# A change to a kernel

A Trainium2 kernel in raw Bass. Each change is traced through the code before it is run; then its result is given, and at the end why.

## The inputs

From the reference program:

~~~python
D_MODEL = 1024
BATCH = 1
SEQ = 1024
DEPTH = 1
DEC_BATCH = 8
DEC_SEQ = 4
PAST_LEN = 512
PAGE_SIZE = 128
ATT_HEADS = 4
QK_DIM = D_MODEL // (4 * ATT_HEADS)
QK2 = 2 * QK_DIM
V_DIM = 2 * QK_DIM
Q_W = ATT_HEADS * QK2
ATT_W = ATT_HEADS * V_DIM
POOL_WINDOWS = (2, 4, 8, 16)
POOL_GROUPS = len(POOL_WINDOWS)
POOL_GW = D_MODEL // (2 * POOL_GROUPS)
POOL_W = POOL_GROUPS * POOL_GW
POOL_PAD = max(POOL_WINDOWS) - 1
MIX_W = ATT_W + POOL_W
IN_W = 2 * Q_W + ATT_W + POOL_W
REL_BUCKETS = 32
REL_MAX_DIST = 128
Q_BLOCK = 128
PEER_HEADS = 8
PEER_KEYS = 128
PEER_EXPERTS = PEER_KEYS * PEER_KEYS
PEER_QDIM = 256
PEER_HALF = PEER_QDIM // 2
PEER_TOPK = 16
PEER_BLOCK = 128
PLE_DIM = 256
NEG_INF = -1e30
EPS = 1e-6
kernel_name = 'hymba_diffattn_pool_peer_decode_step'
~~~

The reference program's inputs, by name, type and shape:

~~~text
x_prompt: float32 [1, 1024, 1024]
x_sample: float32 [8, 4, 1024]
cache_k: float32 [1, 40, 128, 4, 128]
cache_v: float32 [1, 40, 128, 4, 128]
page_table: int32 [8, 4]
state_pool: float32 [1, 8, 15, 512]
p_prompt: float32 [1, 1, 1024, 256]
p_sample: float32 [1, 8, 4, 256]
norm_attn_g: float32 [1, 1024]
w_in: float32 [1, 1024, 2048]
lambda_q1: float32 [1, 64]
lambda_k1: float32 [1, 64]
lambda_q2: float32 [1, 64]
lambda_k2: float32 [1, 64]
subln_g: float32 [1, 128]
rel_bias: float32 [32, 4]
pool_w: float32 [1, 4, 128, 128]
pool_scale: float32 [1, 512]
w_out: float32 [1, 1024, 1024]
norm_ffn_g: float32 [1, 1024]
peer_wq: float32 [1, 1024, 2048]
peer_keys: float32 [1, 8, 2, 128, 128]
peer_u: float32 [1, 16384, 1024]
peer_v: float32 [1, 16384, 1024]
norm_pl_g: float32 [1, 1024]
w_pl: float32 [1, 256, 1024]
w_pl_gate: float32 [1, 1024, 1024]
final_norm_g: float32 [1024]
~~~

## The kernel

This version passes the check below. Parts that the changes do not touch are left out, as marked.

~~~python
from collections import namedtuple
from contextlib import ExitStack
import numpy as np
import concourse.bass as bass
from concourse import mybir
D = 1024
T = 128
SEQ = 1024
NT = SEQ // T
DB, DS = 8, 4
NS = DB * DS
PAST, PAGE = 512, 128
NPG = PAST // PAGE
H = 4
QK = 64
HV = 128
W4 = 512
WINDOWS = (2, 4, 8, 16)
PAD = 15
KD = D // 128
BUCKETS, MAX_DIST = 32, 128
PH, NK, TOPK = 8, 128, 16
# ... lines 23 to 34 left out
SG = PH // COPIES
N0 = NT * PH
NN = N0 + SG
SPAN = (NT - 1) * T
STRIP = 1536
NEAR = 2 * T
STRIP0, STRIPW = SPAN - T, 512
PAGES = 8
# ... lines 43 to 62 stand in the diff
OLD_KEYS = 65
# ... lines 64 to 76 stand in the diff
    if W <= 512:
        chunks = [(0, W)]
        scores = [[b + 3 + 2 * h] for h in range(H)]
    else:
        cut = min(512, W - NEAR)
        chunks = [(0, cut), (cut, W)]
        scores = [[b + 3 + 3 * h, b + 4 + 3 * h] for h in range(H)]
    keys = [s[-1] + 2 for s in scores]
    weights = [s[-1] + 3 for s in scores]
    end = weights[-1]
    if t == EARLY:
        load = load_s1 = W_IN_FREE
    else:
        load, load_s1 = (ATT[t - 1].weights[h] + 1 for h in (H - 2, H - 1))
    return Attention(load, load_s1, b, b + 1, b + 2, chunks, scores, keys, weights, weights, (end + 1, end + 2), end + 3,
# ... lines 92 to 112 left out
def front_and_experts(nc, x, xs, cache_k, cache_v, page_table, state, p_t, norm_attn_g, w_in,
# ... lines 114 to 129 left out
    with ExitStack() as whole:
# ... lines 131 to 134 left out
        def cut(flat, at, *shape):
            n = int(np.prod(shape))
            v = flat[:, at:at + n]
            if len(shape) == 2:
                return v.rearrange("p (a b) -> p a b", b=shape[1])
            if len(shape) == 3:
                return v.rearrange("p (a b c) -> p a b c", b=shape[1], c=shape[2])
            return v
        big = sb("big", [T, 16384])
        ring = sb("ring", [T, 16384])
        front = sb("front", [T, 12560])
        ident = sb("ident", [T, T])
        xn_next = sb("xn_next", [T, D])
        g_ffn = sb("g_ffn", [T, D])
        xnT = sb("xnT", [T, KD, T])
# ... lines 150 to 152 left out
        xn_cur = sb("xn_cur", [T, D])
# ... lines 154 to 157 left out
        fold = sb("fold", [T, NS])
# ... lines 159 to 177 left out
        NS2, RT2, R2 = 3, 4, 5
        NS3, RT3, R3 = 6, 7, 8
        NTOP, EREC = 10, 12
        big_a, ring_a, fr = big[:, :], ring[:, :], front[:, :]
# ... lines 182 to 188 stand in the diff
        wst = [cut(fr, i * 2048, KD * 256) for i in range(2)]
        xt = [cut(fr, 4096 + i * D, D) for i in range(2)]
# ... lines 191 to 197 stand in the diff
        biasw = cut(fr, 11264, H, NEAR)
        st = cut(fr, 12288, 64)
        far = cut(fr, 12352, H)
        psc = cut(fr, 12356, H)
        g_sub = cut(fr, 12360, 1)
        g_attn = cut(fr, 12361, KD)
        half = cut(fr, 12369, 2)
# ... lines 205 to 209 left out
        XSS, XRT, XR = 0, 2, 4
        LAMS, LAME, NLAM = 6, 8, 10
# ... lines 212 to 215 left out
        def attention_bufs(t):
# ... lines 217 to 230 left out
            a, at = fr, 4096
# ... lines 232 to 241 left out
        B = [attention_bufs(t) for t in range(NT)]
# ... lines 243 to 279 left out
        A0, A1, S0, S1, WK, TA, TB, RT = range(8)
        names = ("sum0", "sum1", "score0", "score1", "work", "turn0", "turn1", "route")
        own = [whole.enter_context(nc.psum_tensor(names[i], [T, 512], f32)) for i in range(WK, RT + 1)]
        bank = [sc[:, i, :] for i in range(4)] + [o[:, :] for o in own]
        ready = [sem(f"{n}_ready") for n in names]
        free = [sem(f"{n}_free") for n in names]
        uses = [{} for _ in names]
        fills_of = [0 for _ in names]
        def opens(b, key, fills=1):
            assert key not in uses[b], key
            fills_of[b] += fills
            uses[b][key] = (len(uses[b]) + 1, fills_of[b])
            return uses[b][key][0]
        def filled(b, key):
            return uses[b][key][1]
# ... lines 295 to 301 stand in the diff
        const_in = sem("const_in")
        late_in = sem("late_in")
        gain_ready = sem("gain_ready")
        strip_out = [sem(f"strip_out{i}") for i in range(H)]
        bias_in = sem("bias_in")
        lam_sum = sem("lam_sum")
        lam_exp = sem("lam_exp")
        page_idx = sem("page_idx")
        keys_in = sem("keys_in")
        wq_in = [sem(f"wq_in{i}") for i in range(2)]
# ... lines 312 to 314 left out
        x_in = [sem(f"x_in{i}") for i in range(2)]
        x_sq = sem("x_sq")
        x_root = sem("x_root")
        x_norm = sem("x_norm")
# ... lines 319 to 381 left out
        COLUMNS = {0: 0, 1: 1, 2: 3, 3: 2}
# ... lines 383 to 396 left out
        def _(pe):
            for b in range(len(bank)):
                pe.sem_inc(free[b], 1)
            def turn_x(t, src, P=T):
                for c, b in enumerate((TA, TB)):
                    pe.wait_ge(free[b], opens(b, ("x", t)))
                    for k in range(4):
# ... lines 404 to 423 stand in the diff
                    pe.wait_ge(free[b], opens(b, ("project", t, o)))
                    for c in (TA, TB):
                        pe.wait_ge(free[c], emptied(c, ("x", t)))
                at = COLUMNS[o] * W4
                for k in range(4 * part, 4 * part + 4):
                    mm = pe.matmul(bank[b], xTp[t % 2][:, k, :], w_in_sb[:, k, at:at + W4],
# ... lines 430 to 432 left out
            def project_samples(part):
                if part == 0:
                    pe.wait_ge(free[S0], opens(S0, ("project", NT), QUADS))
                    for c in (TA, TB):
                        pe.wait_ge(free[c], emptied(c, ("x", NT)))
                for k in range(4 * part, 4 * part + 4):
                    for o in range(4):
                        at = COLUMNS[o] * W4
                        mm = pe.matmul(bank[S0][o * NS:(o + 1) * NS, :], xTp[0][:, k, 0:NS], w_in_sb[:, k, at:at + W4],
                                       start=(k == 0), stop=(k == KD - 1))
                        if k == KD - 1:
                            mm.then_inc(ready[S0], 1)
# ... lines 445 to 448 left out
            def turn_qk(t):
                if t < EARLY:
                    for o in range(2):
                        b = project_bank(t, o)
                        pe.wait_ge(free[b], emptied(b, ("project", t, o)))
                else:
                    pe.wait_ge(att_in, 16 * 4 * (t - EARLY + 1))
                pe.wait_ge(free[TA], opens(TA, ("q", t)))
                turn_heads(TA, B[t].q)
                pe.wait_ge(free[TB], opens(TB, ("k", t)))
                turn_heads(TB, B[t].k)
            def turn_old_keys():
                pe.wait_ge(old_k_in, 16 * 2)
                pe.wait_ge(free[TA], opens(TA, ("old k", 0)))
                turn_heads(TA, old_k[0])
                pe.wait_ge(free[TB], opens(TB, ("old k", 1)))
                turn_heads(TB, old_k[1])
            def band(t):
                a, w = B[t], band_bank(t)
                if t < EARLY:
                    b = project_bank(t, 2)
                    pe.wait_ge(free[b], emptied(b, ("project", t, 2)))
# ... lines 471 to 473 left out
                pe.wait_ge(free[w], opens(w, ("band", t)))
# ... lines 475 to 488 left out
            def scores(t, h, c):
# ... lines 490 to 502 left out
            def weights(t, h):
# ... lines 504 to 513 left out
            def values(t, h):
                a = B[t]
                if h == 0:
                    pe.wait_ge(free[WK], opens(WK, ("values", t)))
                    if t < EARLY:
                        b = project_bank(t, 3)
                        pe.wait_ge(free[b], emptied(b, ("project", t, 3)))
                    else:
                        pe.wait_ge(vals_in, 16 * NT // 2)
                for c0, b in ((0, TA), (4, TB)):
                    if c0 <= t:
                        pe.wait_ge(free[b], emptied(b, ("weights", t, h)))
# ... lines 526 to 532 left out
            def turn_out(t):
                pe.wait_ge(o_norm, t + 1)
                pe.wait_ge(free[TA], opens(TA, ("heads", t)))
                turn_heads(TA, B[t].avs)
            def out(t, c):
                a = B[t]
                b = (S0, S1)[c]
                if c == 0:
                    pe.wait_ge(w_out_in, 16 * KD if t < EARLY else 16 * 2 * KD)
                    w = band_bank(t)
                    pe.wait_ge(free[w], emptied(w, ("pool", t)))
                    pe.wait_ge(free[TA], emptied(TA, ("heads", t)))
                pe.wait_ge(free[b], opens(b, ("out", t, c)))
# ... lines 546 to 549 left out
            def front_step(s):
                for t in range(NT):
# ... lines 552 to 560 left out
                    for h in range(H):
                        for c, at in enumerate(a.scores[h]):
                            if s == at:
                                scores(t, h, c)
                    for c in range(2):
                        if s == a.out[c]:
                            out(t, c)
# ... lines 568 to 579 stand in the diff
                if s == SAMPLE_TURN:
                    pe.wait_ge(xs_scaled, 1)
                    turn_x(NT, xt[0], NS)
                for part in range(2):
                    if s == SAMPLE_PROJECT + part:
                        project_samples(part)
                for t in range(NT):
                    for h in range(H):
                        if s == ATT[t].weights[h]:
                            weights(t, h)
                for t in range(NT):
                    for h in range(H):
                        if s == ATT[t].values[h]:
                            values(t, h)
# ... lines 594 to 597 left out
            def turn_sample_heads():
                pe.wait_ge(c_in, 16 * 9)
                pe.wait_ge(free[TA], opens(TA, "sample q"))
                turn_heads(TA, q_s, NS)
                pe.wait_ge(free[TB], opens(TB, "sample k"))
                turn_heads(TB, k_s, NS)
            def sample_bias():
                pe.wait_ge(bias_rep, 1)
                pe.wait_ge(free[S0], opens(S0, "sample bias"))
# ... lines 607 to 611 left out
                mm.then_inc(ready[S0], 1)
            def sample_band():
                pe.wait_ge(free[WK], opens(WK, "sample band"))
# ... lines 615 to 620 left out
            def sample_pool():
                pe.wait_ge(free[WK], emptied(WK, "sample band"))
                pe.wait_ge(free[WK], opens(WK, "sample pool"))
# ... lines 624 to 627 left out
            def page_turn(i):
                b = (TA, TB)[i % 2]
                pe.wait_ge(page_in[i % PAGES], 16 * (i // PAGES + 1))
                pe.wait_ge(free[b], opens(b, ("page", i)))
                turn_heads(b, pages[i % PAGES])
            def page_scores(i):
                if i == 0:
                    pe.wait_ge(free[TA], emptied(TA, "sample q"))
# ... lines 636 to 640 left out
                to = by_row(bank[(S0, S1)[pg // 2]][:, (pg % 2) * 256:(pg % 2 + 1) * 256])
# ... lines 642 to 645 left out
            def new_scores():
                pe.wait_ge(free[TB], emptied(TB, "sample k"))
                pe.wait_ge(free[WK], opens(WK, "new scores"))
                to = by_row(bank[WK][0:NS, 0:256])
# ... lines 650 to 808 left out
            def turn_x2(i):
                pe.wait_ge(x2_sq, i + 1)
                for c, b in enumerate((TA, TB)):
                    pe.wait_ge(free[b], opens(b, ("x2", i)))
# ... lines 813 to 816 left out
            def embed(i, c):
                if c == 0:
                    pe.wait_ge(p_in, 16 * (i + 1))
                pe.wait_ge(free[WK], opens(WK, ("embed", i, c)))
# ... lines 821 to 824 left out
            def gate_part(i, c, part):
                b = (S0, S1)[c]
                if part == 0:
                    pe.wait_ge(free[b], opens(b, ("gate", i)))
                    for e in (TA, TB):
                        pe.wait_ge(free[e], emptied(e, ("x2", i)))
# ... lines 831 to 848 left out
            def fold_keys(j):
                if j == 0:
                    pe.wait_ge(keys_in, 16 * 2)
                hp = 2 * FOLD_HEADS[j // 2] + j % 2
                pe.wait_ge(wq_in[j % 2], 16 * (j // 2 + 1))
                for c, b in enumerate((A0, A1)):
# ... lines 855 to 861 stand in the diff
            pe.wait_ge(x_in[0], 16)
            turn_x(0, xt[0])
            pe.wait_ge(gain_ready, 1)
            for h in range(H):
                b = (S0, S1)[h % 2]
                pe.wait_ge(free[b], opens(b, ("strip", h)))
                pe.matmul(bank[b], bias_l[0:BUCKETS + 1, h, :], onehot[0:BUCKETS + 1, :], start=True, stop=True
                          ).then_inc(ready[b], 1)
            for s in range(-LEAD, 0):
                if ROUTE_0 <= s < ROUTE_0 + 3:
                    route(s - ROUTE_0)
# ... lines 873 to 893 left out
        def _(act):
# ... lines 895 to 910 left out
            def keep_fold(j):
                i, at = j // 2, (j % 2) * NK
                if j >= 4 and j % 2 == 0:
                    act.wait_ge(stage_out[i % 2], 16 * (i // 2))
                act.wait_ge(ready[A0], filled(A0, ("fold", j)))
                act.activation(stage[i % 2][:, 0:4, at:at + NK], bank[A0].rearrange("p (a b) -> p a b", a=4), ACT.Copy
                               ).then_inc(free[A0], 1)
            def x_root_of(t, P=T):
                act.wait_ge(x_sq, t + 1)
                c = XRT + t % 2
                act.activation(st[0:P, c:c + 1], st[0:P, XSS + t % 2:XSS + t % 2 + 1], ACT.Sqrt).then_inc(x_root, 1)
            def keep(t, o):
                b = project_bank(t, o)
# ... lines 924 to 927 left out
                if t == EARLY and o == 0:
                    act.wait_ge(ready[S1], filled(S1, ("out", EARLY - 1, 1)))
                    act.wait_ge(x1_out, 16 * 2 * EARLY)
# ... lines 931 to 937 stand in the diff
                if t > EARLY:
                    act.wait_ge(ready[S1], filled(S1, ("scores", t - 1, H - 1, len(ATT[t - 1].chunks) - 1)))
                act.wait_ge(ready[TA], filled(TA, ("q", t)))
# ... lines 941 to 944 left out
            def keep_old_keys():
                act.wait_ge(ready[S0], filled(S0, ("project", NT)))
                for k, b in enumerate((TA, TB)):
                    act.wait_ge(ready[b], filled(b, ("old k", k)))
                    act.activation(B[EARLY].kT[:, :, k * T:(k + 1) * T], bank[b].rearrange("p (a b) -> p a b", a=H),
                                   ACT.Copy).then_inc(free[b], 1)
            def keep_band(t):
# ... lines 952 to 955 left out
                act.activation(B[t].dT, bank[w], ACT.Copy).then_inc(free[w], 1)
            def far_scores(t, h):
                W = ATT[t].chunks[0][1]
                if h >= 2:
                    for b in (TA, TB):
                        act.wait_ge(ready[b], filled(b, ("weights", t, h - 2)))
                else:
                    act.wait_ge(ready[WK], filled(WK, ("pool", t)))
                for e, b in enumerate((S0, S1)):
                    act.wait_ge(ready[b], filled(b, ("scores", t, h, 0)))
                    act.activation(B[t].S[h % 2][:, e, 0:W], bank[b][:, 0:W], ACT.Identity, bias=far[:, h:h + 1],
                                   scale=SCALE).then_inc(free[b], 1)
            def exps(t, h):
                W = (t + 1) * T
                act.wait_ge(s_max, (t * H + h + 1) * 2)
                for e in range(2):
                    col = 2 * (h % 2) + e
                    rows = B[t].S[h % 2][:, e, 0:W]
                    act.activation(rows, rows, ACT.Exp, bias=st[:, NMAX + col:NMAX + col + 1],
                                   accum_out=st[:, LSUM + col:LSUM + col + 1]).then_inc(s_exp, 1)
            def keep_weights(t, h):
# ... lines 977 to 980 left out
                act.wait_ge(ready[TA], filled(TA, ("weights", t, h)))
                act.activation(a.xT[:, 0:n, :], bank[TA][:, 0:n * T].rearrange("p (a b) -> p a b", a=n), ACT.Copy
                               ).then_inc(free[TA], 1)
                if t >= 4:
                    n = t - 3
                    act.wait_ge(ready[TB], filled(TB, ("weights", t, h)))
                    act.activation(at_high[:, 0:n, :], bank[TB][:, 0:n * T].rearrange("p (a b) -> p a b", a=n), ACT.Copy
                                   ).then_inc(free[TB], 1)
            def keep_values(t):
                act.wait_ge(ready[WK], filled(WK, ("values", t)))
# ... lines 991 to 996 left out
            def heads_root(t, P=T):
                act.wait_ge(o_sq, t + 1)
                act.activation(st[0:P, ORT:ORT + H], st[0:P, OSS:OSS + H], ACT.Sqrt).then_inc(o_root, 1)
            def front_step(s):
# ... lines 1001 to 1006 left out
                for t in range(NT):
                    a = ATT[t]
                    for h in range(H):
                        at = a.scores[h]
                        if len(at) == 2 and s == at[0]:
                            if near_part(t, 0)[1] >= near_part(t, 0)[2]:
                                far_scores(t, h)
                        if s == late(at[-1]):
                            exps(t, h)
                for t in range(NT):
                    if s == late(turn_x_slot(t)):
# ... lines 1018 to 1024 stand in the diff
                if s == OLD_KEYS:
                    keep_old_keys()
                for t in range(NT):
                    a = ATT[t]
                    for h in range(H):
                        if s == a.weights[h]:
                            keep_weights(t, h)
                    if s == a.values[H - 1]:
# ... lines 1033 to 1052 left out
            def sample_exps():
                for g in range(2):
                    act.wait_ge(sx_ready, g + 1)
                    act.activation(s_row[:, g, :], s_row[:, g, :], ACT.Exp, bias=st[:, SMX + g:SMX + g + 1],
                                   accum_out=st[:, SSUM + g:SSUM + g + 1]).then_inc(sx_exp, 1)
# ... lines 1058 to 1065 left out
            def keep_rows(g):
                b = (S0, S1)[g]
                act.wait_ge(ready[b], filled(b, ("sample values", g)))
# ... lines 1069 to 1097 left out
            def keep_turned(t):
                if t >= 1:
                    act.wait_ge(ready[RT], filled(RT, t * PH - 1))
# ... lines 1101 to 1110 left out
            def weigh(n, pair):
                at = slice(2 * pair, 2 * pair + 2)
                act.wait_ge(dots_done, n * TOPK + 2 * pair + 2)
                act.activation(hgelu[:, n % 2, at], hdot[:, n % 2, at], ACT.Gelu).then_inc(gelu_done, 1)
# ... lines 1115 to 1120 left out
            def gate_step(i, step):
# ... lines 1122 to 1124 left out
                if step == 10:
                    act.wait_ge(r2_ready, i + 1)
                    for c, b in enumerate((S0, S1)):
                        act.wait_ge(ready[S1], filled(S1, ("gate", i)))
                        act.wait_ge(ready[b], filled(b, ("gate", i)))
                        act.activation(sig[:, c, :], bank[b], ACT.Sigmoid, scale=gst[:, R2:R2 + 1]).then_inc(free[b], 1)
# ... lines 1131 to 1147 stand in the diff
            for n in range(NN):
                t, h = n // PH, n % PH
                for pair in range(PAIRS):
                    s = n * PAIRS + pair
# ... lines 1152 to 1165 left out
        def _(dve):
# ... lines 1167 to 1173 left out
            def constants():
                dve.wait_ge(const_in, 16 * CONSTS)
                for a in range(2):
                    dve.tensor_tensor_reduce(lam_in[:, 2 * a, :], lam_in[:, 2 * a, :], lam_in[:, 2 * a + 1, :],
                                             1.0, 0.0, ALU.mult, ALU.add, st[:, LAMS + a:LAMS + a + 1]
                                             ).then_inc(lam_sum, 1)
                dve.tensor_scalar(g_sub, g_sub, 1.0 - LAM_INIT, None, ALU.mult)
# ... lines 1181 to 1190 stand in the diff
                    dve.wait_ge(stage_out[i % 2], 16 * (i // 2))
                dve.wait_ge(ready[A1], filled(A1, ("fold", j)))
                dve.tensor_copy(stage[i % 2][:, 4:8, at:at + NK], bank[A1].rearrange("p (a b) -> p a b", a=4)
                                ).then_inc(free[A1], 1)
            def mean_eps(cols, width):
                dve.drain()
                return dve.tensor_scalar(cols, cols, 1.0 / width, EPS, ALU.mult, ALU.add)
            def x_stats(t, P=T):
                c = XSS + t % 2
                dve.wait_ge(x_in[t % 2], 16 * (t // 2 + 1))
                dve.tensor_tensor_reduce(junk_x[0:P, :], xt[t % 2][0:P, :], xt[t % 2][0:P, :], 1.0, 0.0,
                                         ALU.mult, ALU.add, st[0:P, c:c + 1])
                mean_eps(st[0:P, c:c + 1], D).then_inc(x_sq, 1)
            def x_turned(t, P=T):
                if t >= 2:
                    b = project_bank(t - 2, 3)
                    dve.wait_ge(ready[b], filled(b, ("project", t - 2, 3)))
                for c, b in enumerate((TA, TB)):
                    dve.wait_ge(ready[b], filled(b, ("x", t)))
                    dve.tensor_tensor(xTp[t % 2][:, 4 * c:4 * c + 4, 0:P],
                                      bank[b][:, 0:4 * P].rearrange("p (a b) -> p a b", a=4),
                                      g_attn[:, 4 * c:4 * c + 4].unsqueeze(2).to_broadcast([T, 4, P]),
                                      ALU.mult).then_inc(free[b], 1)
            def x_factor(t, P=T):
# ... lines 1215 to 1220 stand in the diff
                    dve.wait_ge(qkuv_out[o], 16 * stored(o, NT - 1))
                    ins = dve.tensor_copy(kept[o][0:NS, :], bank[S0][o * NS:(o + 1) * NS, :])
                    ins.then_inc(free[S0], 1) if o == 3 else None
                dve.drain()
                dve.sem_inc(s_kept, 1)
            def near_scores(t, h, c):
                a = B[t]
                W = (t + 1) * T
                lo, near, hi = near_part(t, c)
                if h >= 2:
                    dve.wait_ge(ready[TA], filled(TA, ("weights", t, h - 2)))
                    if t >= 4:
                        dve.wait_ge(ready[TB], filled(TB, ("weights", t, h - 2)))
                elif t == 1:
                    dve.wait_ge(ready[TA], filled(TA, ("weights", 0, h + 2)))
                elif t >= EARLY:
                    dve.wait_ge(free[WK], emptied(WK, ("pool", t)))
                if t == 0 and h == 0:
                    dve.wait_ge(bias_in, 16)
                for e, b in enumerate((S0, S1)):
                    dve.wait_ge(ready[b], filled(b, ("scores", t, h, c)))
# ... lines 1242 to 1245 left out
                    at = near - (t - 1) * T
# ... lines 1247 to 1249 left out
            def largest(t, h):
                chunks = ATT[t].chunks
                if len(chunks) == 2 and near_part(t, 0)[1] >= near_part(t, 0)[2]:
                    for b in (S0, S1):
                        dve.wait_ge(free[b], emptied(b, ("scores", t, h, 0)))
# ... lines 1255 to 1259 left out
            def combine(t, h):
# ... lines 1261 to 1265 left out
                if h == 0 and t >= 2:
                    dve.wait_ge(free[WK], emptied(WK, ("values", t - 2)))
# ... lines 1268 to 1273 left out
                dve.scalar_tensor_tensor(out=S[:, 0, 0:W], in0=S[:, 1, 0:W], scalar=st[:, KAPPA:KAPPA + 1],
                                         in1=S[:, 0, 0:W], op0=ALU.mult, op1=ALU.add).then_inc(a_ready, 1)
            def pooled(t):
                w = band_bank(t)
                if t > EARLY:
                    dve.wait_ge(ready[S1], filled(S1, ("out", t - 1, 1)))
# ... lines 1280 to 1284 left out
                dve.tensor_tensor(B[t].xT[:, H:2 * H, :], bank[w].rearrange("p (a b) -> p a b", a=H),
                                  psc.unsqueeze(2).to_broadcast([T, H, T]), ALU.mult).then_inc(free[w], 1)
            def heads_sum(t, sq, avs, P=T):
# ... lines 1288 to 1290 left out
                mean_eps(st[0:P, OSS:OSS + H], HV).then_inc(o_sq, 1)
            def heads_norm(t, avs, P=T):
# ... lines 1293 to 1296 left out
                dve.tensor_tensor(av, av, st[0:P, OREC:OREC + H].unsqueeze(2).to_broadcast([P, H, HV]),
                                  ALU.mult).then_inc(o_norm, 1)
            def heads_turned(t, xT, P=T):
                dve.wait_ge(ready[TA], filled(TA, ("heads", t)))
                dve.tensor_scalar(xT[:, 0:H, :], bank[TA][:, 0:H * P].rearrange("p (a b) -> p a b", a=H),
                                  g_sub, None, ALU.mult).then_inc(free[TA], 1)
            def add_out(t, c):
# ... lines 1304 to 1306 left out
                dve.tensor_tensor(B[t].xr[c], bank[b], B[t].xr[c], ALU.add).then_inc(free[b], 1)
                dve.drain()
                dve.sem_inc(x1_ready, 1)
            def front_step(s):
# ... lines 1311 to 1315 left out
                for t in range(NT):
# ... lines 1317 to 1319 left out
                    if s == late(a.heads):
                        heads_turned(t, B[t].xT)
                    for h in range(H):
                        for c, at in enumerate(a.scores[h]):
                            if s == late(at) and near_part(t, c)[1] < near_part(t, c)[2]:
                                near_scores(t, h, c)
                        if s == late(a.scores[h][-1]):
# ... lines 1327 to 1330 left out
                for t in range(NT):
                    at = turn_x_slot(t)
                    if s == late(at):
                        x_stats(t)
# ... lines 1335 to 1340 stand in the diff
                    x_factor(NT, NS)
                    dve.drain()
                    dve.tensor_scalar(xt[0][0:NS, :], xt[0][0:NS, :], st[0:NS, XR:XR + 1], None, ALU.mult
                                      ).then_inc(xs_scaled, 1)
# ... lines 1345 to 1348 left out
                for t in range(NT):
                    a = ATT[t]
                    if s == a.norm[0]:
                        dve.wait_ge(free[WK], emptied(WK, ("values", t)))
                        if t == 0:
                            dve.wait_ge(ready[RT], filled(RT, ("pool", 1)))
                        heads_sum(t, B[t].dT, B[t].avs)
# ... lines 1356 to 1360 left out
            def sample_scores():
# ... lines 1362 to 1371 left out
                dve.wait_ge(ready[WK], filled(WK, "new scores"))
                dve.scalar_tensor_tensor(
                    out=rows16(s_Tn[0:NS, :]), in0=rows16(bank[WK][0:NS, 0:256]), scalar=SCALE,
                    in1=per_row(bx_raw[0:NS, :]), op0=ALU.mult, op1=ALU.add).then_inc(free[WK], 1)
# ... lines 1376 to 1553 left out
            def add_sum(t):
# ... lines 1555 to 1559 left out
                P = filled_m * NS
# ... lines 1561 to 1565 left out
            def gate_step(i, step):
                t = GATE_JOBS[i][0]
                if step == 0:
# ... lines 1569 to 1575 left out
                    mean_eps(gst[:, NS2:NS2 + 1], D).then_inc(x2_sq, 1)
                if step == 3:
                    for c, b in enumerate((TA, TB)):
                        dve.wait_ge(ready[b], filled(b, ("x2", i)))
                        dve.tensor_tensor(x2T[:, 4 * c:4 * c + 4, :], bank[b].rearrange("p (a b) -> p a b", a=4),
                                          g_pl[:, 4 * c:4 * c + 4].unsqueeze(2).to_broadcast([T, 4, T]),
                                          ALU.mult).then_inc(free[b], 1)
                    dve.wait_ge(x2_root, i + 1)
                    dve.reciprocal(gst[:, R2:R2 + 1], gst[:, RT2:RT2 + 1]).then_inc(r2_ready, 1)
                for c in range(2):
                    if step == 11 + 2 * c:
                        half_c = slice(c * W4, (c + 1) * W4)
                        b = (S0, S1)[c]
                        dve.wait_ge(free[b], emptied(b, ("gate", i)))
                        dve.wait_ge(ready[WK], filled(WK, ("embed", i, c)))
                        dve.tensor_tensor(sig[:, c, :], sig[:, c, :], bank[WK], ALU.mult).then_inc(free[WK], 1)
                        dve.drain()
                        dve.tensor_tensor(x2[:, half_c], x2[:, half_c], sig[:, c, :], ALU.add)
                if step == 13:
# ... lines 1595 to 1597 left out
                    mean_eps(gst[:, NS3:NS3 + 1], D).then_inc(y_sq, 1)
                if step == 15:
# ... lines 1600 to 1602 left out
                    dve.scalar_tensor_tensor(out=x2[:, :], in0=x2[:, :], scalar=gst[:, R3:R3 + 1],
                                             in1=g_fin, op0=ALU.mult, op1=ALU.mult).then_inc(y_ready, 1)
            def choose_part(n, pair):
# ... lines 1606 to 1614 left out
                    other_pairs(n)
                if pair == 5:
                    split_pairs(n)
                if pair == 6:
# ... lines 1619 to 1634 stand in the diff
            lay_gates(0)
            for n in range(NN):
                t, h = n // PH, n % PH
                if h == 0:
# ... lines 1639 to 1661 left out
        @block.gpsimd
        def _(pool):
            pool.wait_ge(w_in_in[KD - 1], 16)
            for i in range(2):
# ... lines 1666 to 1674 stand in the diff
                k = n * TOPK + j
                if j == 0:
                    pool.wait_ge(idx_ready, n + 1)
                if k == 0:
                    pool.wait_ge(ready[S1], filled(S1, ("out", EARLY - 1, 1)))
# ... lines 1680 to 1684 left out
                pool.indirect_dma_start(uv_rows[:, k % RING, :], None, uv,
                                        bass.IndirectOffsetOnAxis(ap=idx[:, n % PH, j:j + 1], axis=0)
                                        ).then_inc(row_in[k % RING], 16)
            def fetch_page(i):
                if i == 0:
                    pool.wait_ge(page_idx, 1)
                    pool.wait_ge(ready[RT], filled(RT, STREAMED - 1))
# ... lines 1692 to 1715 left out
        def _(sp):
            def tile_rows(t):
                return slice(t * T, (t + 1) * T)
            def load_x(t):
                if t < NT:
                    sp.dma_start(xt[t % 2], x[tile_rows(t), :]).then_inc(x_in[t % 2], 16)
                else:
                    sp.dma_start(xt[0][0:NS, :], xs).then_inc(x_in[0], 16)
            def load_w_in(k):
                sp.dma_start(w_in_sb[:, k, :], w_in[k * T:(k + 1) * T, :]).then_inc(w_in_in[k], 16)
# ... lines 1726 to 1831 left out
            def step(s):
# ... lines 1833 to 1854 left out
                for t in range(NT):
# ... lines 1856 to 1860 left out
                    if s == a.heads:
# ... lines 1862 to 1864 left out
                        for c in range(2):
                            cols = slice(c * W4, (c + 1) * W4)
                            sp.dma_start(B[t].xr[c], x[tile_rows(t), cols]).then_inc(xr_in, 16)
                    if s == late(a.out[1]):
                        sp.wait_ge(x1_ready, 2 * (t + 1))
                        for c in range(2):
                            cols = slice(c * W4, (c + 1) * W4)
                            sp.dma_start(x1_d[tile_rows(t), cols], B[t].xr[c]).then_inc(x1_out, 16)
                for i, hd in enumerate(FOLD_HEADS):
                    if s == fold_slot(2 * i + 1):
                        for b in (A0, A1):
                            sp.wait_ge(free[b], emptied(b, ("fold", 2 * i + 1)))
# ... lines 1877 to 1880 left out
                for h in range(PH):
                    if s == BACK_FREE + h:
                        sp.wait_ge(ready[S1], filled(S1, ("out", NT - 1, 1)))
                        sp.dma_start(wqk_sb[:, h, :], wqk_d[h]).then_inc(wqk_in, 16)
                if s == PAIRS:
                    sp.wait_ge(ready[S1], filled(S1, ("scores", EARLY - 1, H - 1, 0)))
# ... lines 1887 to 1899 left out
                for c in range(2):
                    for half in range(2):
                        if s == C_OUT + 4 * c + 2 * half:
                            load_sample_out(c, half)
                if s == C_OUT + 3:
                    sp.wait_ge(o_sq, NT + 1)
                    sp.wait_ge(free[WK], emptied(WK, "sample heads"))
# ... lines 1907 to 1910 left out
                        sp.dma_start(x1_d[SEQ + q * NS:SEQ + (q + 1) * NS, :], xs_r[0:NS, :]).then_inc(x1_out, 16)
                if C_END <= s < C_END + KD + 3:
                    load_gate(s - C_END)
                for i, (t, s0) in enumerate(GATE_JOBS):
# ... lines 1915 to 1923 stand in the diff
                sp.dma_start(strip_view(h * T * STRIPW, [[STRIPW, T], [1, STRIPW]]), strip_sbuf[h]).then_inc(strip_out[h], 16)
            load_early()
            for h in range(H):
                sp.wait_ge(strip_out[h], 16)
            sp.dma_start(biasw, strip_view(T - 1, [[STRIPW - 1, T], [T * STRIPW, H], [1, NEAR]])).then_inc(bias_in, 16)
            for k in range(KD):
                load_rows(B[0].wo, w_out, k, w_out_in)
            for dst, src in ((g_ffn[:, :], norm_ffn_g.partition_broadcast(T)), (iota[:, :], c_iota.partition_broadcast(T)),
                             (fold[:, :], c_fold[:, 0:NS])):
                sp.dma_start(dst, src).then_inc(late_in, 16)
            for s in range(-LEAD, NN * PAIRS + 1):
# ... lines 1935 to 1961 left out
def sample_bands():
    cur = np.zeros((NS, H, NS), np.float32)
    old = np.zeros((DB * PAD, H, NS), np.float32)
    for g, w in enumerate(WINDOWS):
        for b in range(DB):
            for i in range(DS):
                at = PAD + i
# ... lines 1969 to 2027 left out
~~~

## The check

Each version is built for the chip and then run in the instruction-level simulator with its race detector on. The run must end, and the outputs must be finite and agree with the reference within bounds. A version can fail by a data race, a semaphore race, a deadlock, NaN or inf, wrong values, a read of memory that it has not written, or a refusal by the build. The simulator fills memory that was never written with NaN and refuses most reads of bytes that still belong to an earlier tile.

## Change 1, to the kernel above

~~~diff
--- before.py
+++ after.py
@@ -43,20 +43,20 @@
 NPAGE = DB * NPG
 EARLY = 2
 STREAMED = 29
-LEAD = 19
+LEAD = 18
 def late(s):
     return s + (1 if s >= 0 else 0)
 def turn_x_slot(t):
-    return 10 * (t - EARLY) if t >= EARLY else -LEAD + t
+    return 10 * (t - EARLY) if t >= EARLY else -LEAD
 def project_slot(t, o, half):
-    return 10 * (t - EARLY) + 2 + 2 * o + half if t >= EARLY else -LEAD + t * (1 + o)
+    return 10 * (t - EARLY) + 2 + 2 * o + half if t >= EARLY else -LEAD
 def kept_slot(t, o):
     s = project_slot(t, o, 1)
     return s + 1 if t >= EARLY else s
-FOLD_HEADS = (2, 3, 4, 5, 6, 7, 0, 1)
+FOLD_HEADS = (4, 5, 6, 7, 2, 3, 0, 1)
 FOLDS = 2 * PH
 def fold_slot(j):
-    return -LEAD + (5 + j // 2 if j < 12 else j - 1)
+    return -LEAD + (3, 4, 5, 6, 7, 8, 9, 10, 10, 11, 12, 12, 13, 13, 14, 14)[j]
 ROUTE_0 = -3
 SAMPLE_NORM, SAMPLE_TURN, SAMPLE_PROJECT, SAMPLE_KEEP = 52, 58, 60, 63
 W_IN_FREE = 62
@@ -64,13 +64,13 @@
 Attention = namedtuple("Attention", "load load_s1 turn band pool chunks scores keys weights values norm heads out")
 def attention_slots(t):
     if t < EARLY:
-        b = -LEAD + (1, 4)[t]
+        b = -LEAD + 1
         first = -LEAD + (2, 6)[t]
         scores = [[first + h] for h in range(H)]
         weights = [first + 2 + h for h in range(H)]
         values = [first + 3 + h for h in range(H)]
         end = values[-1]
-        return Attention(None, None, b, b + 1, b + 2, [(0, (t + 1) * T)], scores, weights, weights, values,
+        return Attention(None, None, b, b + t, b + t + 1, [(0, (t + 1) * T)], scores, weights, weights, values,
                          (end + 1, end + 1), end + 2, (end + 3, end + 4))
     b = {2: 67, 3: 84, 4: 101, 5: 123, 6: 145, 7: 167}[t]
     W = (t + 1) * T
@@ -182,7 +182,10 @@
         uv_rows = cut(ring_a, 0, RING, 2 * D)
         keys_sb = [gate_d[:, :, :, :].rearrange("p a b c -> p (a b c)").rearrange("p (a b) -> p a b", b=NK),
                    xn_cur[:, :].rearrange("p (a b) -> p a b", b=NK)]
-        wq_st = [xnT[:, :, :].rearrange("p a b -> p (a b)"), cut(ring_a, 14848, D)]
+        def wq_st(j):
+            if j % 2:
+                return cut(ring_a, 14848, D)
+            return xnT[:, :, :].rearrange("p a b -> p (a b)") if j < PH else xn_cur[:, :]
         stage = [cut(fr, i * 2048, KD, 256) for i in range(2)]
         w_in_sb = cut(big_a, 0, KD, 2048)
         wqk_sb = cut(big_a, 0, PH, KD * 256)
@@ -191,7 +194,7 @@
         xTp = [cut(fr, 6144 + i * D, KD, T) for i in range(2)]
         kept = [cut(fr, 8192 + i * W4, W4) for i in range(4)]
         junk_x = cut(fr, 10240, W4).bitcast(bf16)
-        lam_in = cut(fr, 7680, 4, QK)
+        lam_in = xn_next[:, 0:4 * QK].rearrange("p (a b) -> p a b", b=QK)
         strip_sbuf = [cut(fr, 8192 + i * W4, W4) for i in range(H)]
         onehot = cut(fr, 7168, W4)
         bias_l = cut(fr, 10752, H, T)
@@ -295,7 +298,9 @@
         def emptied(b, key):
             return uses[b][key][0] + 1
         def project_bank(t, o):
-            return (A0, A1, S0, S1)[o] if t == 0 else ((A0, A1) if t < EARLY else (S0, S1))[o % 2]
+            if t < EARLY:
+                return ((A0, A1, S0, S1), (WK, RT, TA, TB))[t][o]
+            return (S0, S1)[o % 2]
         def band_bank(t):
             return RT if t == 1 else WK
         first_in = sem("first_in")
@@ -404,20 +409,22 @@
                         mm = pe.transpose(bank[b][:, k * P:(k + 1) * P], src[0:P, (4 * c + k) * T:(4 * c + k + 1) * T],
                                           ident[0:P, 0:P])
                     mm.then_inc(ready[b], 1)
-            def project_first():
-                for o in range(4):
-                    b = project_bank(0, o)
-                    pe.wait_ge(free[b], opens(b, ("project", 0, o)))
-                for c in (TA, TB):
-                    pe.wait_ge(free[c], emptied(c, ("x", 0)))
+            def project_early():
+                for t in range(EARLY):
+                    for c in (TA, TB):
+                        pe.wait_ge(free[c], emptied(c, ("x", t)))
+                    for o in range(4):
+                        b = project_bank(t, o)
+                        pe.wait_ge(free[b], opens(b, ("project", t, o)))
                 for k in range(KD):
                     pe.wait_ge(w_in_in[k], 16)
-                    for o in range(4):
-                        b, at = project_bank(0, o), COLUMNS[o] * W4
-                        mm = pe.matmul(bank[b], xTp[0][:, k, :], w_in_sb[:, k, at:at + W4],
-                                       start=(k == 0), stop=(k == KD - 1))
-                        if k == KD - 1:
-                            mm.then_inc(ready[b], 1)
+                    for t in range(EARLY):
+                        for o in range(4):
+                            b, at = project_bank(t, o), COLUMNS[o] * W4
+                            mm = pe.matmul(bank[b], xTp[t][:, k, :], w_in_sb[:, k, at:at + W4],
+                                           start=(k == 0), stop=(k == KD - 1))
+                            if k == KD - 1:
+                                mm.then_inc(ready[b], 1)
             def project(t, o, part):
                 b = project_bank(t, o)
                 if part == 0:
@@ -568,12 +575,14 @@
                 if s == OLD_KEYS:
                     turn_old_keys()
                 if s == -LEAD:
-                    project_first()
-                for t in range(NT):
-                    if t and s == turn_x_slot(t):
+                    pe.wait_ge(x_in[1], 16)
+                    turn_x(1, xt[1])
+                    project_early()
+                for t in range(EARLY, NT):
+                    if s == turn_x_slot(t):
                         pe.wait_ge(x_in[t % 2], 16 * (t // 2 + 1))
                         turn_x(t, xt[t % 2])
-                    for o in range(4 if t else 0):
+                    for o in range(4):
                         for part in range(2):
                             if s == project_slot(t, o, part):
                                 project(t, o, part)
@@ -855,7 +864,7 @@
                     pe.wait_ge(free[b], opens(b, ("fold", j)))
                     for k in range(4):
                         mm = pe.matmul(bank[b][:, k * NK:(k + 1) * NK],
-                                       wq_st[j % 2][:, (4 * c + k) * T:(4 * c + k + 1) * T],
+                                       wq_st(j)[:, (4 * c + k) * T:(4 * c + k + 1) * T],
                                        keys_sb[hp // PH][:, hp % PH, :], start=True, stop=True)
                     mm.then_inc(ready[b], 1)
             pe.wait_ge(first_in, 16 * 4)
@@ -931,7 +940,7 @@
                 if t >= EARLY and stored(o, t - 1):
                     act.wait_ge(qkuv_out[o], 16 * stored(o, t - 1))
                 act.wait_ge(ready[b], filled(b, ("project", t, o)))
-                to = (B[t].q, B[t].k, B[t].u, B[t].v[t])[o] if t < EARLY else kept[o]
+                to = (B[0].q, B[0].k, B[0].u, B[0].v[0])[o] if t == 0 else kept[o]
                 act.activation(to, bank[b], ACT.Copy, scale=st[:, XR + t % 2:XR + t % 2 + 1]).then_inc(free[b], 1)
             def keep_turned_qk(t):
                 a = B[t]
@@ -1018,7 +1027,7 @@
                         x_root_of(t)
                 for t in range(NT):
                     for o in range(4):
-                        if s == kept_slot(t, o):
+                        if t != 1 and s == kept_slot(t, o):
                             keep(t, o)
                 if s == SAMPLE_NORM:
                     x_root_of(NT, NS)
@@ -1131,17 +1140,16 @@
                 if step == 14:
                     act.wait_ge(y_sq, i + 1)
                     act.activation(gst[:, RT3:RT3 + 1], gst[:, NS3:NS3 + 1], ACT.Sqrt).then_inc(y_root, 1)
+            act.wait_ge(lam_sum, 2)
+            act.activation(st[:, LAME:LAME + 2], st[:, LAMS:LAMS + 2], ACT.Exp).then_inc(lam_exp, 1)
             for s in range(-LEAD, 0):
                 if s in (ROUTE_0, ROUTE_0 + 2):
                     gates((s - ROUTE_0) // 2)
                 front_step(s)
-                if s == -LEAD:
-                    act.wait_ge(lam_sum, 2)
-                    act.activation(st[:, LAME:LAME + 2], st[:, LAMS:LAMS + 2], ACT.Exp).then_inc(lam_exp, 1)
                 for j in range(FOLDS):
                     if s == fold_slot(j):
                         keep_fold(j)
-                if s == ROUTE_0 - 3:
+                if s == ROUTE_0 - 2:
                     norm_root(0)
                 if s == ROUTE_0 - 1:
                     keep_turned(0)
@@ -1181,10 +1189,12 @@
                 dve.tensor_copy(pagef, ptab)
                 dve.drain()
                 dve.tensor_scalar(pidx[:, :], pagef, float(PAGE), row, ALU.mult, ALU.add).then_inc(page_idx, 1)
+            def lam_constant():
                 dve.wait_ge(lam_exp, 1)
                 dve.tensor_tensor(st[:, SNM:SNM + 1], st[:, LAME + 1:LAME + 2], st[:, LAME:LAME + 1], ALU.subtract)
                 dve.drain()
                 dve.tensor_scalar(st[:, NLAM:NLAM + 1], st[:, SNM:SNM + 1], LAM_INIT, None, ALU.subtract)
+                dve.drain()
             def keep_fold(j):
                 i, at = j // 2, (j % 2) * NK
                 if j >= 4 and j % 2 == 0:
@@ -1215,6 +1225,11 @@
                 dve.wait_ge(x_root, t + 1)
                 dve.reciprocal(st[0:P, XR + t % 2:XR + t % 2 + 1], st[0:P, XRT + t % 2:XRT + t % 2 + 1]
                                ).then_inc(x_norm, 1)
+            def keep_second(o):
+                b = project_bank(1, o)
+                dve.wait_ge(ready[b], filled(b, ("project", 1, o)))
+                dve.tensor_scalar((B[1].q, B[1].k, B[1].u, B[1].v[1])[o], bank[b], st[:, XR + 1:XR + 2], None, ALU.mult
+                                  ).then_inc(free[b], 1)
             def keep_samples():
                 dve.wait_ge(ready[S0], filled(S0, ("project", NT)))
                 for o in range(4):
@@ -1335,6 +1350,10 @@
                         x_turned(t)
                     if s == (at + 2 if t >= EARLY else at):
                         x_factor(t)
+                if s == -LEAD:
+                    lam_constant()
+                    for o in range(4):
+                        keep_second(o)
                 if s == SAMPLE_NORM:
                     x_stats(NT, NS)
                 if s == SAMPLE_NORM + 2:
@@ -1619,16 +1638,15 @@
                     pick_keys(n)
                 if pair == 7:
                     join_keys(n)
+            constants()
             for s in range(-LEAD, 0):
                 if s in (ROUTE_0, ROUTE_0 + 2):
                     choose((s - ROUTE_0) // 2)
                 front_step(s)
-                if s == -LEAD:
-                    constants()
                 for j in range(FOLDS):
                     if s == fold_slot(j):
                         keep_fold(j)
-                if s == ROUTE_0 - 3:
+                if s == ROUTE_0 - 2:
                     dve.wait_ge(late_in, 16 * 3)
                     norm_sum(0)
                     norm_scale(0)
@@ -1666,9 +1684,9 @@
                 pool.dma_start(keys_sb[i], keys_t[i * PH:(i + 1) * PH].rearrange("h d k -> d h k")).then_inc(keys_in, 16)
             for j in range(FOLDS):
                 if j >= 2:
-                    pool.wait_ge(ready[A1], filled(A1, ("fold", j - 2)))
+                    pool.wait_ge(ready[A1], filled(A1, ("fold", j - 1 if j == PH else j - 2)))
                 hp = 2 * FOLD_HEADS[j // 2] + j % 2
-                pool.dma_start(wq_st[j % 2], wq_t[hp * T:(hp + 1) * T, :]).then_inc(wq_in[j % 2], 16)
+                pool.dma_start(wq_st(j), wq_t[hp * T:(hp + 1) * T, :]).then_inc(wq_in[j % 2], 16)
             pool.dma_start(npool_s[:, 0:PAD - DS, :], state.rearrange("(b r) n -> b r n", b=DB)[:, DS:PAD, :]
                            ).then_inc(state_out, 16)
             def fetch(n, j):
@@ -1915,9 +1933,9 @@
                     if t < NT and s == s0 + 16:
                         after_gate(i)
             load_x(0)
+            load_x(1)
             for k in range(KD):
                 load_w_in(k)
-            load_x(1)
             for h in range(H):
                 b = (S0, S1)[h % 2]
                 sp.wait_ge(free[b], emptied(b, ("strip", h)))
~~~

### Trace

1. Hunks in order.
- LEAD goes 19 to 18. turn_x, project and kept for t=0,1 all sit in slot -18. FOLD_HEADS is reordered and fold_slot becomes a table.
- ATT[0] and ATT[1]: turn at offset 1 for both, band at 1 and 2, pool at 2 and 3 (offset from -LEAD).
- `wq_st` becomes a function: odd j uses the ring, even j below 8 uses xnT, other even j uses xn_cur.
- `lam_in` moves from front 7680 to xn_next.
- `project_bank(1, o)` becomes WK, RT, TA, TB.
- PE: project_early, with turn_x(1) in slot -18. fold_keys uses the new wq_st.
- ACT: keep for t=1 is removed; the lambda exponent moves before the loop; norm_root(0) moves to ROUTE_0-2.
- DVE: constants is split into constants and lam_constant; keep_second is added; norm moves to ROUTE_0-2.
- Pool: the fold load gate changes at j=8. SP: load_x(1) moves before w_in.

2. Bank counts for TA. Initially free[TA]=1. ("x",0) is use 1 and ("x",1) is use 2, waiting for 2, given by x_turned(0). project_early waits for `emptied(c, ("x", 1))`=3, then opens ("project",1,2) as use 3, waiting for 3. DVE keep_second(2) raises it to 4, which ("q",0) needs. TB runs alike with o=3. WK: use 1 is ("project",1,0); band(0) is use 2 and needs keep_second(0). RT: project(1,1) precedes band(1). Eight distinct banks are accumulated, each with start only at k=0, so no group clears another's bits.

3. Can slot -18 deadlock? DVE runs constants, then x_stats, x_turned and x_factor for t=0, then for t=1. ACT computes the exponent after lam_sum 2, then x_root(0) and x_root(1), then keep(0,o). PE has turned x0 before the loop, then turns x1, needing free[TA]=2 from x_turned(0). x_factor(0) needs x_root 1, which needs x_sq 1: already given. x_turned(1) follows the PE turn. Then w_in arrives and projects; ACT empties A0..S1 and DVE empties WK..TB. lam_constant needs lam_exp, which ACT gave before its loop. No cycle. constants waits for const_in; its issuing line is left out, and no printed wait makes it depend on slot -18.

4. Is onehot (front 7168..7679) overwritten too early by xTp[1] (7168..8191)? x_turned(1) waits for ready[TA] of ("x",1). PE issues that turn after the four strip matmuls, and the Trainium skill's TensorE page says matmuls complete in program order. Closed. The old lam_in bytes lay in the same range, 7680..7935, which explains its move.

5. lam_in in xn_next: 4·64=256 columns of 1024. Its reader is constants, at the head of the DVE loop, after const_in. The printed DVE norm steps at slot -5 are on the same engine and far later. The load goes through the name lam_in; its line is left out.

6. keep_second: in0 is PSUM, the scalar is st[:, XR+1] in SBUF, out is SBUF; only one tensor comes from PSUM, so it is legal. XR+1 is written by x_factor(1), and lam_constant stands between with drains, the last being the added `dve.drain()`. The same-engine read after write is closed. PE readers wait on `emptied(b, ("project", t, o))`: WK and RT for q,k, TA for u, TB for v. These name the new banks through project_bank, and the increments are on the DVE writes.

7. lam_exp and NLAM: ACT reads LAMS after lam_sum=2, where each increment hangs on its reduce. DVE reads LAME after lam_exp. The SNM write to its read has a drain.

8. Do tiles 0 and 1 collide with the earlier turn and band? qT: in the old schedule turn(1) was at offset 4 while scores(0,3) ran at 5, so qT had to be separate already. dT: `if t == 0: dve.wait_ge(ready[RT], filled(RT, ("pool", 1)))` before heads_sum(0) suggests dT is shared. Then keep_band(1) in slot 2 must follow pool(0), also in slot 2. ACT waits for band(1) ready; if PE takes tiles in ascending order, pool(0) precedes band(1), and completion in order closes it. The PE loop header `for t in range(NT):` is printed, its band and pool lines are left out. The offset b+t fits just this order.

9. xT upper half: pooled(1) now at 3, before at 6; out(0) reads at 11 and 12 in both schedules. A shared half would already have been overwritten, so the move adds no overlap between the tiles.

10. Folds. hp = 2·FOLD_HEADS[j//2]+j%2. j=0..7 covers heads 4..7, hp 8..15, keys_sb[1]=xn_cur. j=8..15 covers heads 2,3,0,1, hp 0..7, keys_sb[0]. The j=8 load overwrites xn_cur; Pool waits for fold 7 (`j - 1 if j == PH`), the last reader of those keys. j=9 also waits for fold 7, j=10 for fold 8, and j=14 for fold 12. With j-2 at j=8 only fold 6 would have been covered, so the gate is exact. wq_in[0] counts 16·5 at j=8, with one load in flight per semaphore.

11. Fold slots 3,4,...,9,10,10,11,12,12,13,13,14,14 ascend, so opens and keep orders agree. keep_fold(8) waits for stage_out[0]=32: i=2, stored at slot 8. keep_fold(12) waits for i=4, stored at 11. keep_fold(14) waits for i=5, stored at 12. SP at 12 also waits for x1_ready=2, given by DVE in slot 12. No loop.

12. Does norm_scale(0) at offset 13 overwrite xn_cur before fold 14 at offset 14 reads it? Its body is left out. The pair xn_next/xn_cur, and norms made while the previous tile is in use, suggest that it writes xn_next. Nothing printed shows it writing xn_cur. The suspicion stays unproved. xnT is last read by fold 6 at slot 9, ahead of keep_turned(0) at 14.

13. LEAD shift: norm was at offset 19-6=13 and is now 18-5=13. keep_turned moves from 15 to 14, the slot of heads(1). TA, if used, is counted by opens; o_norm 2 comes from slot 13. route(0) is at offset 15, out(1) at 15 and 16, all negative slots. Whether the norm of tile 0 still follows the x1 store at 12 is not visible.

14. x_in: load_x(1) earlier writes xt[1] (5120..6143), overlapping no printed constant. It only changes issue order.

15. Weighing: every printed producer and reader pair closes. The riskiest new access is the wq load into xn_cur at j=8, closed by the wait on fold 7; next is dT in step 8. The unseen residue is norm_scale's target and the norm's order after the x1 store. The forecast is a pass.

Verdict before the run: it passes the check (chance of passing: 75 in 100).

### Result

The version passed the check. It also gave the right result on a Trainium2 chip.

## Why change 1 passed

A near version failed with a data race:

~~~text
RaceCondition: Single-core race (core 0)
READ(front) without proper synchronization with prior op WRITE(front) which is DVE instruction #24, but this READ is only synchronized with DVE instructions through #23.
Prior Instruction I-16682 : DVE Reciprocal wait:S[x_root]>=2 out=[dt.float32@front_set+12293:[[12560, 128], [1, 1]]] in=[dt.float32@front_set+12291:[[12560, 128], [1, 1]]]  update:S[x_norm]++1
[cut]
~~~

From that version to this one:

~~~diff
--- before.py
+++ after.py
@@ -1190,8 +1190,10 @@
                 dve.drain()
                 dve.tensor_scalar(pidx[:, :], pagef, float(PAGE), row, ALU.mult, ALU.add).then_inc(page_idx, 1)
+            def lam_constant():
                 dve.wait_ge(lam_exp, 1)
                 dve.tensor_tensor(st[:, SNM:SNM + 1], st[:, LAME + 1:LAME + 2], st[:, LAME:LAME + 1], ALU.subtract)
                 dve.drain()
                 dve.tensor_scalar(st[:, NLAM:NLAM + 1], st[:, SNM:SNM + 1], LAM_INIT, None, ALU.subtract)
+                dve.drain()
             def keep_fold(j):
                 i, at = j // 2, (j % 2) * NK
@@ -1350,4 +1352,5 @@
                         x_factor(t)
                 if s == -LEAD:
+                    lam_constant()
                     for o in range(4):
                         keep_second(o)
~~~

In the new slot, `x_factor(1)` writes `st[:, XR + 1]` on DVE, and `keep_second(0)` soon reads that `[T, 1]` column as a per-partition scalar on the same engine. Its wait on `ready[b]` for ("project", 1, 0) does not cover the write. The projection depends on `x_turned(1)`, which DVE issues before `x_factor(1)`.

`lam_constant()`, with its two `dve.drain()` lines, now stands between writer and reader. Either drain covers the reciprocal. The last one also closes off the NLAM write.

The near version has neither the call in that place nor the final drain. Its message names the write: Reciprocal, `x_root` >= 2, output at 12293 = 12288 + XR + 1, DVE instruction #24. The read is ordered only through #23, likely the second multiply of `x_turned(1)`. The message does not print the reader; `keep_second(0)` is likely.

The deciding rule is the race detector's: a read needs an order after the write, even on one engine. The Trainium skill's VectorE page agrees. It reports a `[P,1]` statistic read stale by the next op, says the automatic pipeline DRAIN does not prevent this, and says an intervening DVE op removes it. Whether the near version reads a stale value on a chip is not run; the long projection wait makes it unlikely.

The trace in hindsight. The forecast was right. Step 6 decided it: it names XR+1, its writer `x_factor(1)`, and the drains in `lam_constant` between writer and reader, which is exactly what the near version lacks. It does not say that the `ready[b]` wait would leave this pair open, and step 15 ranks the `xn_cur` load as riskiest instead; its gate on fold 7 does hold.



Step 12 (target of `norm_scale`), step 13 (the norm's order after the x1 store) and parts of steps 3, 5 and 8 rested on left-out lines. The pass settles those doubts for the race detector and the values checked.

To carry over. When an evacuation with a per-partition scalar moves to the engine that computes that scalar, check for a drain or wait after the scalar's write. A wait on the matmul result does not cover it if the matmuls depend only on earlier work of that engine.
